# A change to a kernel

A Trainium2 kernel in raw Bass. Each change is traced through the code before it is run; then its result is given, and at the end why.

## The inputs

From the reference program:

~~~python
D_MODEL = 1024
BATCH = 1
SEQ = 256
DEPTH = 2
DEC_BATCH = 1
DEC_SEQ = 1024
PAST_LEN = 256
GRID_W = 64
N_EVEN = (DEPTH + 1) // 2
N_ODD = DEPTH // 2
A_WIDTH = D_MODEL // 2
A_GROUPS = 4
A_GROUP_DIM = A_WIDTH // A_GROUPS
CHUNK = 128
B_HEADS = 4
B_DK = (D_MODEL // 2) // B_HEADS
B_DV = (D_MODEL // 2) // B_HEADS
RET_CHUNK = 128
ROPE_BASE = 10000.0
ROPE_PAIRS_AXIS = B_DK // 4
POOL_WINDOWS = (2, 4, 8, 16)
POOL_GROUPS = len(POOL_WINDOWS)
POOL_DIM = D_MODEL // POOL_GROUPS
D_FF = 4 * D_MODEL
EPS = 1e-6
QK_W = B_HEADS * B_DK
V_W = B_HEADS * B_DV
IN_SPLITS = (A_WIDTH, 2 * A_WIDTH, 2 * A_WIDTH + QK_W, 2 * A_WIDTH + 2 * QK_W,
             2 * A_WIDTH + 2 * QK_W + V_W, 2 * A_WIDTH + 2 * QK_W + 2 * V_W)
IN_WIDTH = 2 * A_WIDTH + 2 * QK_W + 3 * V_W
OUT_WIDTH = A_WIDTH + V_W
kernel_name = "hybrid_gmlp_retention_pool_diffusion_step"
_drawn_inputs = setup_inputs
def setup_inputs(seed: int = 0) -> dict:
    key = jax.random.key(seed)
    ks = jax.random.split(key, 24)
    f32 = jnp.float32
    nrm = lambda k, shape, s: jax.random.normal(k, shape, f32) * s
    gammas = 1.0 - 2.0 ** (-5.0 - jnp.arange(B_HEADS, dtype=f32))
    decay_base = jnp.log(-jnp.log(gammas))
    return {
        "x_prompt": nrm(ks[0], (BATCH, SEQ, D_MODEL), 1.0),
        "x_sample": nrm(ks[1], (DEC_BATCH, DEC_SEQ, D_MODEL), 1.0),
        "state_ret": nrm(ks[2], (DEC_BATCH, N_EVEN, 2, B_HEADS, B_DK, B_DV), 0.5),
        "c": nrm(ks[3], (DEC_BATCH, D_MODEL), 1.0),
        "c_ctx": nrm(ks[4], (D_MODEL,), 1.0),
        "ada_w": nrm(ks[5], (DEPTH, D_MODEL, 6 * D_MODEL), 0.5 * D_MODEL ** -0.5),
        "ada_b": nrm(ks[6], (DEPTH, 6 * D_MODEL), 0.01),
        "norm_mix": 1.0 + nrm(ks[7], (DEPTH, D_MODEL), 0.05),
        "norm_mlp": 1.0 + nrm(ks[8], (DEPTH, D_MODEL), 0.05),
        "mlp_w1": nrm(ks[9], (DEPTH, D_MODEL, D_FF), D_MODEL ** -0.5),
        "mlp_w2": nrm(ks[10], (DEPTH, D_FF, D_MODEL), D_FF ** -0.5),
        "ev_w_in": nrm(ks[11], (N_EVEN, D_MODEL, IN_WIDTH), D_MODEL ** -0.5),
        "ev_w_s": nrm(ks[12], (N_EVEN, A_GROUPS, CHUNK, CHUNK), CHUNK ** -0.5),
        "ev_b_s": 1.0 + nrm(ks[13], (N_EVEN, A_GROUPS, CHUNK), 0.1),
        "ev_vnorm": 1.0 + nrm(ks[14], (N_EVEN, A_GROUPS, A_GROUP_DIM), 0.05),
        "ev_decay": decay_base[None, None, :] + nrm(ks[15], (N_EVEN, 2, B_HEADS), 0.1),
        "ev_w_out": nrm(ks[16], (N_EVEN, OUT_WIDTH, D_MODEL), OUT_WIDTH ** -0.5),
        "od_w_pool": nrm(ks[17], (N_ODD, POOL_GROUPS, POOL_DIM, POOL_DIM), POOL_DIM ** -0.5),
        "od_pool_scale": 1.0 + nrm(ks[18], (N_ODD, D_MODEL), 0.1),
        "final_norm": 1.0 + nrm(ks[19], (D_MODEL,), 0.05),
    }
def setup_inputs(seed=0):
    import zlib
    import numpy as np
    out = dict(_drawn_inputs(seed))
    spreads = {}
    factors = {'ev_b_s': 3.946,
     'ev_vnorm': 7.988,
     'state_ret': 2.749,
     'norm_mlp': 2.959,
     'od_pool_scale': 3.259}
    for name, (base, spread) in spreads.items():
        noise = np.random.default_rng([zlib.crc32(name.encode()), seed]).standard_normal(out[name].shape)
        drawn = base * np.exp(spread * noise) if base else spread * noise
        out[name] = __import__('jax').numpy.asarray(drawn.astype(out[name].dtype))
    for name, factor in factors.items():
        out[name] = (out[name] * factor).astype(out[name].dtype)
    return out
~~~

## The kernel

This version passes the check below. Parts that the changes do not touch are left out, as marked.

~~~python
import numpy as np
import concourse.bass as bass
from concourse import mybir
F32 = mybir.dt.float32
F32R = mybir.dt.float32r
ALU = mybir.AluOpType
ACT = mybir.ActivationFunctionType
P = 128
D = 1024
DT = D // P
SAMPLE, PROMPT = 1024, 256
T = SAMPLE + PROMPT
# ... lines 13 to 16 left out
F = 4096
UC = 256
NCH = F // UC
HT = UC // P
NMOD = 6 * DT
# ... lines 22 to 25 left out
TB = [(0, 512, 1), (512, 512, 1), (1024, 256, 0)]
NTB = len(TB)
# ... lines 28 to 41 left out
IN_GROUPS = [NT if tok else NTB * HT for _, _, _, tok in IN_UNITS]
# ... lines 43 to 45 left out
ADA_BATCH = NMOD // NCH
ADA_IN_UNITS = {0: 0, 3: 1, 4: 2, 5: 3, 6: 4, 7: 5, 8: 6, 9: 7}
ADA_IN = ADA_BATCH * len(ADA_IN_UNITS)
ADA_L0 = NMOD - 2 * DT
ADA_OUT_TILES = [range(n, min(n + ADA_BATCH, ADA_L0)) for n in range(ADA_IN, ADA_L0, ADA_BATCH)]
# ... lines 51 to 53 left out
OUT_TOTAL_AT = {8: 0, 14: 1, 19: 2}
# ... lines 55 to 58 left out
BATCHES_IN = len(ADA_IN_UNITS)
BATCHES_L0 = BATCHES_IN + len(ADA_OUT_TILES)
# ... lines 61 to 63 left out
END_BLOCKS = (2, 0, 1)
BY_END = [(t, d) for t in END_BLOCKS for d in range(DT)]
BY_OUT = BY_PAIR[:PAIRS * (N_OUT - 1)] + [(t, DT - HT + f) for t in END_BLOCKS for f in range(HT)]
FIRST_TILE = [0, 2, 6, NT]
# ... lines 68 to 171 left out
def after(eng, sem, n):
    if isinstance(n, int) and n <= 0:
        return
    eng.wait_ge(sem, n)
def build(nc, ctx, x_prompt, x_sample, state_ret, c, c_ctx, ada_w, ada_b, norm_mix, norm_mlp, mlp_w1, mlp_w2,
# ... lines 177 to 185 left out
    X = at("X", A_X, [P, DT, T])
# ... lines 187 to 195 left out
    ada_two = {4: X[:, :, 512:1024], 0: hL_f[:, :, 512:1024], 6: at("ada0_m", A_M, [P, DT, 2 * UC])[:, :, :], 2: hH_f[:, :, 512:1024]}
# ... lines 197 to 259 left out
    ident = csm[:, 0:P]
    edges = csm[:, P + 2:P + 66].rearrange("p (g s e) -> p g s e", g=4, s=2)
    vec = small("vec", [P, 68])
    adab = small("adab", [P, 2 * NMOD])
    sc2 = small("sc2", [P, DT, 2])
    mod = small("mod", [P, 2, NMOD, 2])
# ... lines 266 to 279 left out
    ones = small("ones", [P, P])
    r_b = [at(f"relu{i}", A_AD + 3 + 2 * i, [P, 512]) for i in range(3)]
    G_KB = {"G1": (A_X, A_X + 8), "G2": (A_X + 16, A_X + 24), "G3": (A_X + 32, A_M), "G4": (A_M + 8, A_M + 16)}
    gH = {g: at(f"{g}H", a, [P, HD, 512], F32R) for g, (a, _) in G_KB.items()}
    gL = {g: at(f"{g}L", b, [P, HD, 512], F32R) for g, (_, b) in G_KB.items()}
    gF = {g: at(f"{g}F", b, [P, HD, 512]) for g, (_, b) in G_KB.items()}
# ... lines 286 to 291 left out
    qsH = [at(f"qsH{c}", a, [P, 4, 512], F32R) for c, (a, _) in enumerate(SUM_KB)]
    qsL = [at(f"qsL{c}", b, [P, 4, 512], F32R) for c, (_, b) in enumerate(SUM_KB)]
    qsF = [at(f"qsF{c}", b, [P, 4, 512]) for c, (_, b) in enumerate(SUM_KB)]
# ... lines 295 to 299 left out
    ada_st = [at("ada_st_in", A_AD, [P, DT, ADA_BATCH * P]), at("ada_st_mlp", A_E, [P, DT, ADA_BATCH * P])]
    ada_acc = [at("ada_acc_in", A_V + 8, [P, ADA_BATCH, 2, P]), at("ada_acc_mlp", A_AD, [P, ADA_BATCH, 2, P])]
    kx = [at(f"kx{i}", A_V + 4 * i, [P, 2, HEADS, P]) for i in range(2)]
    gt = [at(f"gt{i}", A_V + 4 * i, [P, 2, 2, UC]) for i in range(2)]
    S = [[at("SF0", A_AD, [P, HEADS, P]), at("SF1", A_AD + 2, [P, HEADS, P])],
         [at("SB0", A_M + 18, [P, HEADS, P]), at("SB1", A_V + 8, [P, HEADS, P])]]
    state_slot = [at(f"state_slot{n}", (A_L + 4 * (n - 2) if n < 7 else A_H), [P, 2, HEADS, P]) for n in range(2, SLOT_END)]
    assert base + off[0] * KB <= nc.sbuf_usable_end, (base + off[0] * KB, nc.sbuf_usable_end)
# ... lines 308 to 314 stand in the diff
    g_dram = nc.dram_tensor("gate_spill", [4, P, NT, UC], F32, kind="Internal").ap()
    m_dram = nc.dram_tensor("mid_spill", [NSUP, len(PIECES), P, 2, 512], F32, kind="Internal").ap()
    ada_v = [ada_w[l].rearrange("(k p) f -> p k f", p=P) for l in range(2)]
    win_v = ev_w_in[0].rearrange("(k p) f -> p k f", p=P)
# ... lines 319 to 336 left out
    w_raw, w_hi, w_lo, a_raw, a_acc, a_mm = sem("w_raw"), sem("w_hi"), sem("w_lo"), sem("a_raw"), sem("a_acc"), sem("a_mm")
    a_col = sem("a_col")
# ... lines 339 to 342 left out
    sp_mm, t_ok, a_ok, a_hi, a_lo, a_spilled = (sem("sp_mm"), sem("t_ok"), sem("a_ok"), sem("a_hi"), sem("a_lo"),
# ... lines 344 to 377 left out
    def cols(tb):
        t0, w, _ = TB[tb]
        return slice(t0, t0 + w)
# ... lines 381 to 386 left out
    def pair_pass(out, w_hi_ap, w_lo_ap, m_hi_ap, m_lo_ap, first, last, weights_moving=False, chained=False):
        if weights_moving:
            terms = ((m_hi_ap, w_hi_ap), (m_hi_ap, w_lo_ap), (m_lo_ap, w_hi_ap))
        else:
            terms = ((w_hi_ap, m_hi_ap), (w_hi_ap, m_lo_ap), (w_lo_ap, m_hi_ap))
# ... lines 392 to 397 stand in the diff
    ROW_BANK = bank[6]
    NTH = {1: 0, 2: 1, 3: 2}
    STAT = {1: 3, 2: 9, 3: 6}
    MLP_NTH = {1: 0, 3: 1}
# ... lines 402 to 444 left out
    def sum_full(s, i, c):
        return s4[:, :] if isinstance(s, int) and s == 0 and (i, c) == (4, 0) else qsF[c][:, i - 1, :]
    def rows_of(m, i):
        return m[:, :].rearrange("p (k n) -> p k n", k=HT)[:, :, 512 * i:512 * (i + 1)]
    def slot_free(U):
# ... lines 450 to 455 left out
        if U == U_POOL:
            return (m1_mm[0], NTB * HT * NCH)
        if U == U_POOL + 1:
            return (m2_mm[0], products(0, NCH))
# ... lines 460 to 462 left out
    def _(sp):
# ... lines 464 to 483 left out
        def ada_load(batch, pr, l, col, tiles=ADA_BATCH):
            after(sp, a_acc, ADA_OPS * batch)
            sp.dma_start(ada_st[pr][:, :, 0:tiles * P], ada_v[l][:, :, bass.ds(col, tiles * P)]).then_inc(a_raw, 16)
# ... lines 487 to 500 left out
        for tb in range(NTB):
# ... lines 502 to 506 left out
            sp.dma_start(x_dram[:, :, cols(tb)], X[:, :, cols(tb)]).then_inc(x_spilled, 16)
        for v in range(N_IN):
# ... lines 509 to 511 left out
            if v in ADA_IN_UNITS:
                b = ADA_IN_UNITS[v]
                ada_load(b, 0, 0, (2 * DT + ADA_BATCH * b) * P)
# ... lines 515 to 536 left out
            if v == 10:
                sp.wait_ge(a_acc, ADA_OPS * BATCHES_IN)
# ... lines 539 to 593 left out
        for tb in range(NTB):
            sp.wait_ge(sc_mm, min(4 * (tb + 1), NT))
            sp.wait_ge(qd_ok, 2 * min(4 * (tb + 1), NT))
            sp.dma_start(X[:, :, cols(tb)], x_dram[:, :, cols(tb)]).then_inc(x_back[tb], 16)
# ... lines 598 to 633 left out
        def first_stores(s, c):
# ... lines 635 to 641 left out
            elif c == 0:
                sp.wait_ge(w_lo, U_ONE + NCH)
                sp.wait_ge(q_add, 4 * (NCH - PLAIN))
# ... lines 645 to 657 left out
        for i in range(2):
            sp.dma_start(x_dram[:, HD * i:HD * (i + 1), :], X[:, HD * i:HD * (i + 1), :]).then_inc(x_kept, 16)
# ... lines 660 to 675 left out
        for p, ds, signal in (("5", slice(0, 3), x_kept), ("6", slice(3, 4), x_kept), ("7", slice(4, 6), x_again),
# ... lines 677 to 681 left out
            sp.dma_start(X[:, ds, :], x_dram[:, ds, :]).then_inc(signal, 16)
# ... lines 683 to 686 left out
        for name in PIECES:
            sp.wait_ge(*out_done(name, (NCH if name in ("B11", "B21", "B22", "p", "T1") else NCH - 2)))
# ... lines 689 to 713 left out
    def _(act):
# ... lines 715 to 736 left out
        def evict_last(d):
            act.wait_ge(xt_mm, 2 * DT + d + 1)
            nc.scalar.activation(X[:, d, cols(2)], x_bank(2, d)[:, 0:PROMPT], ACT.Copy).then_inc(xt_act, 1)
# ... lines 740 to 760 left out
        act.dma_start(ada_rows[0:2 * NMOD, :], ada_b.rearrange("l (k p) -> (l k) p", p=P)).then_inc(const_in, 16)
# ... lines 762 to 806 left out
        G, gates = 0, 0
        for ui, (kind, half, _, tok) in enumerate(IN_UNITS):
            for g in range(IN_GROUPS[ui]):
# ... lines 810 to 825 left out
                act.wait_ge(in_mm, G // HT * HT + HT if ui == 0 else G + 1)
# ... lines 827 to 864 left out
                if kind in ("gf", "gb") and g % (NT // 2) == NT // 2 - 1:
                    act.wait_ge(in_ev, G)
# ... lines 867 to 904 left out
        def tile_sd(q, nth):
            c, j0, j1 = STAT[q], FIRST_TILE[nth], FIRST_TILE[nth + 1]
            act.wait_ge(n_sq, NT * NTH[q] + j1)
            nc.scalar.activation(ysum[:, j0:j1, c + 1], ysum[:, j0:j1, c], ACT.Sqrt, bias=eps_t[:, :], scale=1.0 / D).then_inc(n_sd, 1)
# ... lines 909 to 921 left out
        def pooled_hi(n):
            nth, g = UNITS[n]
            w, cond = TB[END_BLOCKS[nth]][1:]
            for f in range(HT):
# ... lines 926 to 928 left out
                nc.scalar.activation(pF[:, f, 0:w], bank[2 + f][:, 0:w], ACT.Identity, scale=gain[2][:, d, cond:cond + 1],
                                     bias=zt[:, d, cond:cond + 1]).then_inc(p_full, 1)
# ... lines 931 to 947 left out
        def mlp(l, ch, first=False, last=False):
# ... lines 949 to 983 left out
        def mlp_fast(l, ch):
# ... lines 985 to 993 left out
            def high(name, src=None):
                hi, _, full = hidden(name)
# ... lines 996 to 1102 left out
        def first_pass(s, c):
# ... lines 1104 to 1121 left out
            act.wait_ge(m_dve, d0 if isinstance(s, int) and c == 1 else d0 - 2)
# ... lines 1123 to 1143 left out
        def second_pass(s, plain=False):
            act.wait_ge(m2_mm[1], PER2 * s) if not isinstance(s, int) or s > 0 else act.wait_ge(m_mm, first_mm(NCH - 1) + 9)
# ... lines 1146 to 1192 left out
        act.wait_ge(m_mm, first_mm(NCH - 1) + M_AT["4"])
# ... lines 1194 to 1197 left out
        act.wait_ge(m_mm, first_mm(NCH - 1) + M_AT["3"])
# ... lines 1199 to 1217 left out
    def _(pool):
# ... lines 1219 to 1223 left out
        nc.gpsimd.memset(ones[:, :], 1.0).then_inc(fill_ok, 1)
# ... lines 1225 to 1232 left out
        for ui, (kind, half, _, tok) in enumerate(IN_UNITS):
# ... lines 1234 to 1260 left out
        for k in range(NT + 2):
# ... lines 1262 to 1267 left out
            if n >= 0:
# ... lines 1269 to 1274 left out
                nc.gpsimd.tensor_tensor(y0, y0, y1, ALU.add).then_inc(b_ok, 1)
# ... lines 1276 to 1279 left out
        def band_tables():
# ... lines 1281 to 1291 left out
            for i, c0 in enumerate((PADW, P)):
                nc.gpsimd.tensor_tensor(bandE[i][:, :, :], bandT[:, :, c0:c0 + PADW], edges[:, :, i, :], ALU.mult).then_inc(band_step, 1)
            pool.wait_ge(band_step, 15)
            nc.gpsimd.tensor_tensor(bandM[:, :, PADW:PADW + P], bandT[:, :, PADW:PADW + P],
                                    ident.unsqueeze(1).to_broadcast([P, 4, P]), ALU.subtract).then_inc(band_step, 1)
            for i, c0 in enumerate((0, P - PADW)):
                nc.gpsimd.tensor_tensor(bandE[i][:, :, :], bandE[i][:, :, :],
                                        ident[:, c0:c0 + PADW].unsqueeze(1).to_broadcast([P, 4, PADW]), ALU.subtract).then_inc(band_step, 1)
# ... lines 1300 to 1303 left out
            for i, c0 in enumerate((0, P)):
                nc.gpsimd.tensor_copy(bandS[i][:, :, c0:c0 + PADW], bandE[i][:, :, :]).then_inc(band_step, 1)
# ... lines 1306 to 1311 left out
        def mlp(l, ch, first=False, last=False):
# ... lines 1313 to 1317 left out
        def mlp_fast(l, ch):
# ... lines 1319 to 1323 left out
            nc.gpsimd.tensor_tensor(s1, a21, a22, ALU.add).then_inc(s_add[l], 1)
# ... lines 1325 to 1338 left out
        mlp(0, NCH - 1, last=True)
# ... lines 1340 to 1345 left out
        def quarter_add(full, tb, d, k):
            pool.wait_ge(h_lo, GRP * 3 if tb == 1 else GRP * 2 + DT + d + 1)
            nc.gpsimd.tensor_tensor(full[:, k, :], h_part(3, 0, d, tb).bitcast(F32), h_part(3, 1, d, tb).bitcast(F32),
                                    ALU.add).then_inc(g_add, 1)
# ... lines 1350 to 1353 left out
        def next_sums(ch, c, m0=None):
# ... lines 1355 to 1361 left out
            nc.gpsimd.tensor_tensor(f1, a21, a22, ALU.add).then_inc(q_add, 1)
# ... lines 1363 to 1374 left out
        def first_pass(s, c):
            ch = 2 * s + c
            sum1_lo(ch, 4)
            if not (isinstance(s, int) and c == 1):
# ... lines 1379 to 1384 left out
        def sum2(s, i, cs=range(2)):
            for c in cs:
# ... lines 1387 to 1390 left out
                a, b, op = {1: (a21, a22, ALU.add), 2: (f[0], a11, ALU.subtract), 3: (a11, a21, ALU.subtract),
# ... lines 1392 to 1400 left out
        def second_pass(s, plain=False):
            if not isinstance(s, int) or s > 0:
# ... lines 1403 to 1436 left out
        for i, p in ((1, "5"), (2, "6"), (3, "7")):
            pool.wait_ge(m_mm, first_mm(NCH - 1) + M_AT[p])
# ... lines 1439 to 1455 left out
    def _(dve):
        V = nc.vector
# ... lines 1458 to 1460 left out
            V.reciprocal(ysum[:, n0:n1, 2], ysum[:, n0:n1, 1]).then_inc(rstd_ok, 1)
        def gains(q):
            l, m = q // 2, q % 2
            v0 = (32 if m else 16) + DT * l
# ... lines 1465 to 1476 stand in the diff
            V.tensor_copy(X[:, d, cols(tb)], x_bank(tb, d)[:, 0:TB[tb][1]]).then_inc(xt_ev, 1)
        def pair_mods(p):
            dve.wait_ge(row_mm, p + 1)
            js = slice(2 * p, 2 * p + 2)
            V.tensor_tensor(mod[:, 0, 0:2 * DT, :].rearrange("p (s j) c -> p s j c", s=2)[:, :, js, :],
                            ADA_BANK[:, 0:4 * DT].rearrange("p (s j c) -> p s j c", s=2, c=2)[:, :, js, :],
                            adab[:, 0:2 * DT].rearrange("p (s j) -> p s j", s=2)[:, :, js].unsqueeze(3).to_broadcast([P, 2, 2, 2]),
                            ALU.add).then_inc(pair_mod if p < 3 else mod_ok, 1)
            dve.wait_ge(pair_mod, p + 1) if p < 3 else dve.wait_ge(mod_ok, 1)
            V.scalar_tensor_tensor(out=gain[0][:, js, :], in0=mod[:, 0, DT + 2 * p:DT + 2 * p + 2, :], scalar=1.0,
                                   in1=vec[:, 16 + 2 * p:18 + 2 * p].unsqueeze(2).to_broadcast([P, 2, 2]),
                                   op0=ALU.add, op1=ALU.mult).then_inc(pair_gain if p < 3 else gain_ok, 1)
            dve.wait_ge(pair_gain, p + 1) if p < 3 else dve.wait_ge(gain_ok, 1)
        def modulated(tb, d):
            w, cond = TB[tb][1:]
# ... lines 1492 to 1498 left out
            V.scalar_tensor_tensor(out=hs_b[i % 2][:, 0:w], in0=X[:, d, cols(tb)], scalar=gain[0][:, d, cond:cond + 1],
                                   in1=x_row(tb)[:, 0:w], op0=ALU.mult, op1=ALU.mult).then_inc(hs_ok, 1)
        def lower(tb, d):
            w, cond = TB[tb][1:]
            i = DT * tb + d
            dve.wait_ge(h_hi, i + 1)
            V.scalar_tensor_tensor(out=hL[:, d, cols(tb)], in0=hs_b[i % 2][:, 0:w], scalar=shift(0, d, cond),
# ... lines 1506 to 1517 stand in the diff
                acc = ada_acc[pr][:, 0:tiles, cond, :]
                src = ada_st[pr][:, k, 0:tiles * P].rearrange("p (j n) -> p j n", j=tiles)
                if k == 0:
                    V.tensor_scalar(acc, src, sc2[:, k, cond:cond + 1], None, ALU.mult).then_inc(a_acc, 1)
                else:
                    dve.wait_ge(a_acc, ADA_OPS * batch + i - 1)
                    V.scalar_tensor_tensor(out=acc, in0=src, scalar=sc2[:, k, cond:cond + 1], in1=acc,
                                           op0=ALU.mult, op1=ALU.add).then_inc(a_acc, 1)
        def update(mm, n, ev, src, gate_ap, t, d, own=None):
# ... lines 1527 to 1529 left out
            V.scalar_tensor_tensor(out=X[:, d, cols(t)], in0=src[:, 0:TB[t][1]], scalar=gate_ap, in1=X[:, d, cols(t)],
                                   op0=ALU.mult, op1=ALU.add).then_inc(ev, 1)
        def summed_unit(unit, done, first, k0, k1):
            for k in range(k0, k1):
                dve.wait_ge(ada0_in[ada0_half(unit, k)], 16)
                for c in range(2):
# ... lines 1536 to 1538 left out
                    else:
                        dve.wait_ge(done, first + 2 * k + c - 1)
                        V.scalar_tensor_tensor(out=ada_sum[unit][:, c, :], in0=ada0(unit)[:, k, :], scalar=sc2[:, k, c:c + 1],
                                               in1=ada_sum[unit][:, c, :], op0=ALU.mult, op1=ALU.add).then_inc(done, 1)
        for d in range(DT):
            x_evict(0, d)
            if d == VEC_AT:
# ... lines 1546 to 1548 left out
                V.tensor_copy(adab[:, :], bank[4][:, 0:2 * NMOD]).then_inc(vec_ev, 1)
# ... lines 1550 to 1611 left out
        for half in range(HT):
            ui = 3 + half
            b = ADA_IN_UNITS[ui]
            for g6 in range(NTB * HT):
                i, tb = NTB * HT * half + g6, g6 // HT
                g, w = HT * half + g6 % HT, TB[tb][1]
# ... lines 1618 to 1620 left out
                V.scalar_tensor_tensor(out=ga[i % 2][:, 0:w].rearrange("p (c i) -> p c i", **chunks),
# ... lines 1622 to 1624 left out
                                       op0=ALU.mult, op1=ALU.add).then_inc(t_ok, 1)
                dve.wait_ge(t_ok, i + 1)
                dve.wait_ge(in_ev, IN_CUM[ui] + g6 + 1)
# ... lines 1628 to 1631 left out
        for hd in range(2 * HEADS):
            dve.wait_ge(swap_in[hd % 2], 32 * (hd // 2 + 1))
            V.tensor_tensor(swap[hd % 2][:, :], swap[hd % 2][:, :], rope[:, 1, :], ALU.mult).then_inc(rot_s, 1)
            dve.wait_ge(rot_s, hd + 1)
            dve.wait_ge(rot_c, hd + 1)
            V.tensor_tensor(qk[:, hd, 0:SAMPLE], qk[:, hd, 0:SAMPLE], swap[hd % 2][:, :], ALU.add).then_inc(rot_ok, 1)
# ... lines 1638 to 1645 stand in the diff
        for j, st in enumerate(ADVANCE):
            for d in range(2):
                dve.wait_ge(kt_mm, 2 * j + d + 1)
                after(dve, kv_mm, 2 * (j - 2) + d + 1)
                V.tensor_tensor(kx[j % 2][:, d, :, :], bank[4 + d][:, :].rearrange("p (h e) -> p h e", h=HEADS),
                                kd[:, 4 * d:4 * d + 4].unsqueeze(2).to_broadcast([P, HEADS, P]), ALU.mult).then_inc(kx_ok, 1)
            for d in range(2):
# ... lines 1653 to 1658 left out
                for h in range(HEADS):
                    e = V.scalar_tensor_tensor(out=dst[:, h, :], in0=src[:, h, :], scalar=cd[:, 4 * d + h:4 * d + h + 1],
                                               in1=bank[6 + d][:, h * P:(h + 1) * P], op0=ALU.mult, op1=ALU.add)
# ... lines 1662 to 1704 left out
        def tile_rs(q, nth):
            c, j0, j1 = STAT[q], FIRST_TILE[nth], FIRST_TILE[nth + 1]
            dve.wait_ge(n_sd, NTB * MLP_NTH[q] + nth + 1)
            V.reciprocal(ysum[:, j0:j1, c + 2], ysum[:, j0:j1, c + 1]).then_inc(n_rs, 1)
        def norm_scaled(q, nth, d):
            tb, i = END_BLOCKS[nth], DT * nth + d
            w, cond = TB[tb][1:]
            dve.wait_ge(n_row, NTB * MLP_NTH[q] + nth + 1)
            after(dve, h_lo, GRP * TURN[q] + i - 1 if i > 1 else 0)
            V.scalar_tensor_tensor(out=XG[q][i % 2][:, 0:w], in0=X[:, d, cols(tb)], scalar=gain[q][:, d, cond:cond + 1],
                                   in1=ROW_BANK[:, 0:w], op0=ALU.mult, op1=ALU.mult).then_inc(n_xg, 1)
        def norm_lower(q, nth, d):
            tb, i = END_BLOCKS[nth], DT * nth + d
            dve.wait_ge(h_hi, GRP * TURN[q] + i + 1)
            V.scalar_tensor_tensor(out=h_part(q, 1, d, tb), in0=XG[q][i % 2][:, 0:TB[tb][1]], scalar=shift(q, d, TB[tb][2]),
                                   in1=h_part(q, 0, d, tb).bitcast(F32), op0=ALU.add, op1=ALU.subtract).then_inc(h_lo, 1)
# ... lines 1721 to 1746 left out
        def out_update(i):
# ... lines 1748 to 1750 left out
            update(out_mm, i + 1, out_ev, bank[OUT_BANK[i]], mod[:, 0, 2 * DT + d, TB[t][2]:TB[t][2] + 1], t, d)
        for i in range(PAIRS * (N_OUT - 1)):
            out_update(i)
            if i in ADA_OUT_AT:
                b, part = ADA_OUT_AT[i]
                ada_part(BATCHES_IN + b, 1, part, 4, len(ADA_OUT_TILES[b]))
# ... lines 1757 to 1759 left out
        for nth in range(NTB):
# ... lines 1761 to 1765 left out
                if (nth, d) == (0, 4):
                    out_update(PAIRS * N_OUT - 3)
                if (nth, d) == (1, 2):
                    out_update(PAIRS * N_OUT - 1)
# ... lines 1770 to 1777 stand in the diff
            V.reciprocal(ysum[:, j, 2:3], ysum[:, j, 1:2]).then_inc(yt_rstd, 1)
            if j == 0:
                dve.wait_ge(fin_in, 16)
            dve.wait_ge(yt_rstd, j + 1)
# ... lines 1782 to 1793 stand in the diff
            gains(2)
            V.tensor_tensor(gpool[:, :, :], mod[:, 1, 2 * DT:3 * DT, :], vec[:, 56:56 + DT].unsqueeze(2).to_broadcast([P, DT, 2]),
                            ALU.mult).then_inc(gain_ok, 1)
            gains(3)
            dve.wait_ge(band_mm, 1)
            for g in range(len(WINDOWS)):
                z = V.tensor_tensor(zt[:, HT * g:HT * (g + 1), :], mod[:, 1, HT * g:HT * (g + 1), :],
                                    ADA_BANK[:, BAND_COL + 2 * g:BAND_COL + 2 * g + 2].unsqueeze(1).to_broadcast([P, HT, 2]), ALU.mult)
            z.then_inc(gain_ok, 1)
            dve.wait_ge(gain_ok, 6)
        def mlp(l, ch, first=False, last=False):
# ... lines 1805 to 1811 left out
            for g in range(NTB * HT):
# ... lines 1813 to 1819 left out
                if l == 0 and g >= 2 and not first:
                    ada_part(BATCHES_L0 + ch, 1, g - 2, 4)
            hidden_lo(NTB * HT - 1)
            for i, (t, d) in enumerate(BY_END if first or last else BY_BLOCK):
                n = products(l, ch) + i
                update(m2_mm[l], n + 1, m2_ev[l], bank[2 + i % 4], mod[:, l, 5 * DT + d, TB[t][2]:TB[t][2] + 1], t, d,
                       (m2_ev[l], products(l, ch) if last else n + 1 - GRP))
                if l == 0 and first and i in ADA_FIRST_AT:
                    ada_part(BATCHES_L0, 1, ADA_FIRST_AT[i], 4)
# ... lines 1829 to 1841 left out
        def mlp_fast(l, ch):
# ... lines 1843 to 1850 left out
            def evict(n):
                t, d = FAST_TILE[n]
                own = earlier(FAST_TILE, n)
                update(m2_mm[l], p0 + n + 1, m2_ev[l], bank[FAST_BANK[n]], mod[:, l, 5 * DT + d, TB[t][2]:TB[t][2] + 1], t, d,
                       (m2_ev[l], p0 + own + 1))
            def ada(part):
                if l == 0:
                    ada_part(BATCHES_L0 + ch, 1, part, 4)
# ... lines 1859 to 1900 left out
        with dve.Fori(1, NCH - 1) as ch:
            mlp_fast(0, ch)
        mlp(0, NCH - 1, last=True)
# ... lines 1904 to 1927 left out
        def quarters():
# ... lines 1929 to 1936 left out
            for k in range(HD):
                dve.wait_ge(g_full, HD + k + 1)
                V.tensor_tensor(g2[:, k, :], g3[:, k, :], full00[:, k, :], ALU.add).then_inc(g_full, 1)
        def quarter_four(part):
            g2, g4 = gF["G2"], gF["G4"]
            for k in range(HD):
# ... lines 1943 to 1945 left out
                else:
                    V.tensor_tensor(g4[:, k, :], g4[:, k, :], h_part(3, 1, HD + k, 0).bitcast(F32), ALU.add).then_inc(g_full, 1)
# ... lines 1948 to 1967 left out
        def first_pass(s, c):
            ch = 2 * s + c
            m0, a0, d0 = first_mm(ch), first_act(ch), first_dve(ch)
            def total(name, buf, src, p, copy):
                dve.wait_ge(m_mm, m0 + M_AT[p])
                dve.wait_ge(m_act, a0 + A_AT[copy])
                V.tensor_tensor(buf[:, :], buf[:, :], src[:, :], ALU.add).then_inc(m_dve, 1)
# ... lines 1975 to 1984 left out
            if isinstance(s, int) and c == 1:
# ... lines 1986 to 1989 left out
            if not isinstance(s, int):
# ... lines 1991 to 1996 left out
        def second_pass(s, plain=False):
            for p in SEQ2:
                t, d0 = SECOND_TO[p]
                own, back = SAME_TILE[p]
                for d in range(HD):
                    if isinstance(s, int) and s == 0 and own != p and back == 1 or isinstance(s, int) and s == 0 and own == p:
# ... lines 2003 to 2010 left out
                    update(m2_mm[1], at2(s, p, d), m2_ev[1], bank[b], mod[:, 1, 5 * DT + d0 + d, TB[t][2]:TB[t][2] + 1], t, d0 + d,
                           before)
                for name, ahead in (LOW_FIRST if isinstance(s, int) and s == 0 else LOW_AFTER).get(p, ()):
# ... lines 2014 to 2039 left out
        for i, (t, d) in enumerate(BY_LAST):
            update(m2_mm[1], M2_END + i + 1, m2_ev[1], bank[LAST_BANK[i % 4]], mod[:, 1, 5 * DT + d, TB[t][2]:TB[t][2] + 1], t, d,
                   (m2_ev[1], M2_END))
            for j in END_DVE_AT.get(i, ()):
# ... lines 2044 to 2056 stand in the diff
            if tb == 1 and d < 2:
                pe.wait_ge(row_ok, 4)
            elif tb == 2 and d >= 2:
                pe.wait_ge(xt_act, d - 1)
            else:
                after(pe, xt_ev, same + 1)
            for n in range(TB[tb][1] // P):
                mm = nc.tensor.transpose(x_bank(tb, d)[:, n * P:(n + 1) * P], xtok[tb][:, n, d * P:(d + 1) * P], ident)
            mm.then_inc(xt_mm, 1)
        def mod_columns(p):
            pe.wait_ge(row_ok, p + 1)
            for i in range(4):
                j = DT * (1 - i // 2) + 2 * p + i % 2
                mm = nc.tensor.transpose(ADA_BANK[:, 2 * j:2 * j + 2], mod_rows[0:2, 512 * (p % 2) + P * i:512 * (p % 2) + P * (i + 1)],
                                         ident[0:2, 0:2])
            mm.then_inc(row_mm, 1)
        def token_scale(tb):
# ... lines 2074 to 2077 left out
            for n in range(TB[tb][1] // P):
                mm = nc.tensor.matmul(x_row(tb)[:, n * P:(n + 1) * P], ysum[:, n0 + n, 2:3].to_broadcast([P, P]), ident,
# ... lines 2080 to 2083 left out
        for d in range(DT):
            x_transposes(0, d)
            if d == VEC_AT:
                pe.wait_ge(const_in, 16 * 9)
                nc.tensor.transpose(bank[5][:, 0:68], rows[0:68, :], ident[0:68, 0:68]).then_inc(vec_mm, 1)
                nc.tensor.transpose(bank[4][:, 0:2 * NMOD], ada_rows[0:2 * NMOD, :],
                                    ident[0:2 * NMOD, 0:2 * NMOD]).then_inc(vec_mm, 1)
# ... lines 2091 to 2111 left out
        token_scale(0)
        ada_unit(1, 0)
        ada_summed(5, sum5_acc, SUM5_BASE)
        ada_unit(6, 1)
# ... lines 2116 to 2124 stand in the diff
                n = RSTEPS[st][d]
                if j == 0:
                    pe.wait_ge(rot_ok, 2 * HEADS)
                after(pe, kx_ok, 2 * (j - 1) + d + 1)
                for h in range(HEADS):
                    mm = nc.tensor.transpose(bank[4 + d][:, h * P:(h + 1) * P], qk[:, HEADS + h, n * P:(n + 1) * P], ident)
                mm.then_inc(kt_mm, 1)
        def state_values(st):
            j = ADVANCE.index(st)
            for d in range(2):
# ... lines 2135 to 2143 left out
        G = 0
        for ui, (kind, half, _, tok) in enumerate(IN_UNITS):
            pe.wait_ge(w_lo, ui + 1)
            wH, wL = (r[ui % 2][:, :].rearrange("p (k n) -> p k n", k=DT) for r in (ringH, ringL))
            if ui == 0:
                for tb in range(NTB):
                    for k in range(DT):
                        pe.wait_ge(h_lo, DT * tb + k + 1)
                        for g in range(TB[tb][0] // P, (TB[tb][0] + TB[tb][1]) // P):
                            if k == 0:
                                after(pe, in_ev, HT * (g // HT) - 6)
                            ts = slice(g * P, (g + 1) * P)
# ... lines 2156 to 2165 left out
                G = IN_GROUPS[0]
            for g in range(IN_GROUPS[ui] if ui > 0 else 0):
                tb = (0 if g < 4 else 1 if g < 8 else 2) if tok else g // HT
                after(pe, in_ev, G - 2 if G == IN_GROUPS[0] + 2 else G - 3)
                for k in range(DT):
                    if tok:
                        ts = slice(g * P, (g + 1) * P)
                        mm = pair_pass(bank[G % 4][:, 0:UC], wH[:, k, :], wL[:, k, :], hH[:, k, ts], hL[:, k, ts],
                                       k == 0, k == DT - 1, weights_moving=True)
                    else:
                        fs = slice((g % HT) * P, (g % HT + 1) * P)
                        mm = pair_pass(bank[G % 4][:, 0:TB[tb][1]], wH[:, k, fs], wL[:, k, fs], hH[:, k, cols(tb)],
                                       hL[:, k, cols(tb)], k == 0, k == DT - 1)
                mm.then_inc(in_mm, 1)
                G += 1
                if kind == "u":
                    i = NTB * HT * half + g
                    if i == 0:
# ... lines 2184 to 2189 stand in the diff
                        mm = nc.tensor.matmul(bank[4 + i % N_SP][:, n * P:(n + 1) * P], vtok[:, ch, gg * P:(gg + 1) * P],
# ... lines 2191 to 2203 stand in the diff
                    mm = nc.tensor.transpose(WS_BANK[:, g * P:(g + 1) * P], ws_raw[:, g, :], ident)
                mm.then_inc(ws_mm, 1)
        def out_product(G):
            u, g = divmod(G, NTB * HT)
            U = U_OUT + u
            wH, wL = (r[U % 2][:, :].rearrange("p (k n) -> p k n", k=DT) for r in (ringH, ringL))
            tb, fs = BY_OUT[G][0], slice((g % HT) * P, (g % HT + 1) * P)
# ... lines 2211 to 2214 left out
            after(pe, out_ev, 1 + max([i for i in range(G) if OUT_BANK[i] == OUT_BANK[G]], default=-1))
            if G < 2:
                pe.wait_ge(pt_ok, 2 * NT)
            elif G < 4:
                pe.wait_ge(yn_ok, 2 * (NT - 2) + G - 1)
            order = [4, 5, 6, 7, 0, 1, 2, 3]
            for n, k in enumerate(order):
                if G == 0 and k == 0:
                    pe.wait_ge(a_back, 16 * 2 * HEADS)
                mm = pair_pass(bank[OUT_BANK[G]][:, 0:TB[tb][1]], wH[:, k, fs], wL[:, k, fs], hH[:, k, cols(tb)],
# ... lines 2225 to 2227 left out
                norm_step(1, OUT_HOOKS.get((G, n)))
        def tile_in(q, j):
            n = END_TILES[j]
            for d in range(DT):
                mm = nc.tensor.transpose(tile_pair(q, j)[:, d * P:(d + 1) * P], X[:, d, n * P:(n + 1) * P], ident)
            mm.then_inc(n_mm, 1)
        def norm_step(q, step):
# ... lines 2235 to 2247 left out
            else:
                pe.wait_ge(n_rs, NTB * MLP_NTH[q] + j + 1)
                after(pe, n_xg, GRP * MLP_NTH[q] + DT * j)
                j0, j1, c = FIRST_TILE[j], FIRST_TILE[j + 1], STAT[q] + 2
                for i in range(j0, j1):
                    mm = nc.tensor.matmul(ROW_BANK[:, (i - j0) * P:(i - j0 + 1) * P],
                                          ysum[:, i, c:c + 1].to_broadcast([P, P]), ident, start=True, stop=True)
                mm.then_inc(n_row, 1)
        def pool_tile(j):
            nth = sum(1 for f in FIRST_TILE[1:] if f <= j)
            pe.wait_ge(m2_ev[0], products(0, NCH - 1) + DT * (nth + 1))
# ... lines 2259 to 2261 left out
            else:
                pe.wait_ge(gain_ok, 6) if j else pe.wait_ge(relu_ok[0], NTB * HT * NCH)
            tile_in(2, j)
        pe.wait_ge(in_ev, G)
        pe.wait_ge(s_ok, 2 * len(ADVANCE))
        for k in range(NT + 3):
# ... lines 2268 to 2292 left out
            if 0 <= m < NT:
                pe.wait_ge(b_ok, m + 1)
                after(pe, b_lo, m - 1)
                for h in range(HEADS):
                    mm = nc.tensor.transpose(bank[6 + m % 2][:, h * P:(h + 1) * P], yn[m % 2][:, 0, h, :], ident)
                mm.then_inc(bt_mm, 1)
            if NT - 3 <= m < NT - 1:
                out_product(m - NT + 3)
        for G in range(2, N_OUT * NTB * HT):
# ... lines 2302 to 2316 stand in the diff
        def tokens(j):
            n = LAST_TILES[j]
            pe.wait_ge(m2_ev[1], END_NEED[j])
            for i in range(j):
                if END_PAIR[i] == END_PAIR[j] and END_PAIR[j] not in END_PAIR[i + 1:j]:
                    pe.wait_ge(yt_ok, i + 1)
            for d in range(DT):
                mm = nc.tensor.transpose(pair[END_PAIR[j]][:, d * P:(d + 1) * P], X[:, d, n * P:(n + 1) * P], ident)
            mm.then_inc(yt_mm, 1)
        def mlp(l, ch, first=False, last=False):
# ... lines 2327 to 2355 left out
            for nth, tb in enumerate(blocks):
                pe.wait_ge(mid_lo[l], halves(l, ch) + HT * (nth + 1))
                for d in range(DT):
# ... lines 2359 to 2364 left out
                    if l == 0 and last:
                        if i == 14:
                            ada_of_chunk(ch, 1)
                        if i == 11:
                            ada_of_chunk(ch, 0)
                            pe.wait_ge(band_ok, 1)
                            for g in range(len(WINDOWS)):
                                mm = nc.tensor.matmul(ADA_BANK[:, BAND_COL + 2 * g:BAND_COL + 2 * g + 2], ones[:, :],
# ... lines 2373 to 2379 left out
        def mlp_fast(l, ch):
# ... lines 2381 to 2388 left out
            def second_product(n):
# ... lines 2390 to 2395 left out
                mH, mL, _ = hidden(m_name)
                pair_pass(bank[FAST_BANK[n]][:, :], wH, wL, mH, mL, p not in CHAIN, True, chained=True).then_inc(m2_mm[l], 1)
            def prompt_product(n):
# ... lines 2399 to 2401 left out
                for k in range(HT):
                    wH, wL = weight(l, f"A{1 + d // HD}{k + 1}", d % HD)
                    mH, mL, _ = hidden(f"p{k}")
# ... lines 2405 to 2437 left out
        with pe.Fori(1, NCH - 1) as ch:
            mlp_fast(0, ch)
        mlp(0, NCH - 1, last=True)
        pe.wait_ge(w_lo, U_POOL + 1)
        wH, wL = (r[U_POOL % 2][:, :].rearrange("p (k n) -> p k n", k=DT) for r in (ringH, ringL))
        def pool_band(n):
            nth, g = UNITS[n]
            tb = END_BLOCKS[nth]
            t0, w, _ = TB[tb]
            pe.wait_ge(t_lo, (2, 7, NT)[nth])
            for f in range(HT):
                d = HT * g + f
                out = bank[2 + f]
                if n == 0:
                    pe.wait_ge(m2_ev[0], products(0, NCH - 1) + 22)
# ... lines 2453 to 2472 left out
        def pool_product(n):
# ... lines 2474 to 2476 left out
            if n == 0:
                pe.wait_ge(m2_ev[0], products(0, NCH))
# ... lines 2479 to 2550 left out
        def second_pass(s):
            for p in SEQ2:
                same, back = SAME_BANK[p]
                b0 = 0 if p in ("1", "6", "7", "4") else HD
                for c in range(2):
# ... lines 2556 to 2566 left out
                    for d in range(HD):
                        if c == 0 and back == 1 and isinstance(s, int) and s == 0:
                            if p == "1" and d == 0:
                                pe.wait_ge(m_act, first_act(NCH - 1) + A_AT["B21r"])
                            if p == "1" and d == 2:
                                pe.wait_ge(m_dve, first_dve(NCH - 1) + D_AT["s12"])
# ... lines 2573 to 2659 left out
~~~

## The check

Each version is built for the chip and then run in the instruction-level simulator with its race detector on. The run must end, and the outputs must be finite and agree with the reference within bounds. A version can fail by a data race, a semaphore race, a deadlock, NaN or inf, wrong values, a read of memory that it has not written, or a refusal by the build. The simulator fills memory that was never written with NaN and refuses most reads of bytes that still belong to an earlier tile.

## Change 1, to the kernel above

~~~diff
--- before.py
+++ after.py
@@ -308,7 +308,7 @@
     pair = [nc.alloc_psum_tensor(f"bank{i}", [P, 1024], F32) for i in range(4)]
     bank = [pair[i // 2][:, 512 * (i % 2):512 * (i % 2 + 1)] for i in range(8)]
     ADA_BANK, WS_BANK = bank[7], bank[6]
-    ADA_COL0 = 4 * DT
+    ADA_SECOND = bank[5]
     x_dram = nc.dram_tensor("x_spill", [P, DT, T], F32, kind="Internal").ap()
     a_dram = nc.dram_tensor("a_spill", [2, P, HEADS, T], F32, kind="Internal").ap()
     s_dram = nc.dram_tensor("state_spill", [2, NT, P, HEADS * P], F32, kind="Internal").ap()
@@ -392,6 +392,13 @@
         for n, (a, b) in enumerate(terms):
             mm = nc.tensor.matmul(out, a, b, start=first and n == 0, stop=last and n == 2, skip_group_check=chained)
         return mm
+    def ada_tiles(b):
+        return (2 * DT + ADA_BATCH * b, ADA_BATCH) if b < BATCHES_IN else (2 * DT + ADA_OUT_TILES[b - BATCHES_IN][0],
+                                                                          len(ADA_OUT_TILES[b - BATCHES_IN]))
+    def ada_turned(tiles, cond):
+        if 2 * tiles * P <= 512:
+            return ADA_BANK[:, cond * tiles * P:(cond + 1) * tiles * P]
+        return (ADA_BANK, ADA_SECOND)[cond][:, 0:tiles * P]
     TURN = {0: 0, 1: 1, 3: 2}
     def shift(q, d, cond):
         return mod[:, q // 2, 3 * DT * (q % 2) + d, cond:cond + 1]
@@ -1465,12 +1472,19 @@
             V.scalar_tensor_tensor(out=gain[q][:, :, :], in0=mod[:, l, 3 * DT * m + DT:3 * DT * m + 2 * DT, :], scalar=1.0,
                                    in1=vec[:, v0:v0 + DT].unsqueeze(2).to_broadcast([P, DT, 2]),
                                    op0=ALU.add, op1=ALU.mult).then_inc(gain_ok, 1)
-        def mods(l, j0, j1, col, nth, copies=2):
-            V.tensor_tensor(mod[:, l, j0:j1, :],
-                            ADA_BANK[:, col:col + 2 * copies * (j1 - j0)].rearrange("p (j c r) -> p j c r", c=2, r=copies)[:, :, :, 0],
+        def mods(l, j0, j1, nth):
+            dve.wait_ge(a_col, 2 * (BATCHES_IN if nth == 2 else BATCHES_L0))
+            V.tensor_tensor(mod[:, l, j0:j1, :], mod[:, l, j0:j1, :],
                             adab[:, NMOD * l + j0:NMOD * l + j1].unsqueeze(2).to_broadcast([P, j1 - j0, 2]),
                             ALU.add).then_inc(mod_ok, 1)
             dve.wait_ge(mod_ok, nth)
+        def batch_columns(b):
+            j0, tiles = ada_tiles(b)
+            for cond in range(2):
+                dve.wait_ge(a_mm, 2 * b + cond + 1)
+                V.tensor_reduce(out=mod[:, 0, j0:j0 + tiles, cond],
+                                in_=ada_turned(tiles, cond).rearrange("p (j n) -> p j n", j=tiles),
+                                op=ALU.add, axis=mybir.AxisListType.X).then_inc(a_col, 1)
         def x_evict(tb, d):
             i = DT * tb + d
             dve.wait_ge(xt_mm, i + 1)
@@ -1506,12 +1520,11 @@
                                    in1=hH[:, d, cols(tb)].bitcast(F32), op0=ALU.add, op1=ALU.subtract).then_inc(h_lo, 1)
         def ada_part(batch, pr, part, parts, tiles=ADA_BATCH):
             if part == 0:
+                if isinstance(batch, int) and 0 < batch < BATCHES_L0 and batch != BATCHES_IN:
+                    batch_columns(batch - 1)
                 dve.wait_ge(a_raw, 16 * (batch + 1))
-                if isinstance(batch, int) and batch <= BATCHES_L0:
-                    after(dve, a_mm, batch)
-                else:
-                    dve.wait_ge(a_mm, 2 * batch - BATCHES_L0)
-                    dve.wait_ge(a_col, 2 * batch - 2 * BATCHES_L0)
+                after(dve, a_mm, 2 * batch)
+                after(dve, a_col, 2 * batch)
             per = ADA_OPS // parts
             for i in range(per * part, per * (part + 1)):
                 k, cond = divmod(i, 2)
@@ -1638,8 +1651,8 @@
             if hd % 2 == 1:
                 ada_batch(3 + hd // 2)
         ada_batch(BATCHES_IN - 1)
-        dve.wait_ge(a_mm, BATCHES_IN)
-        mods(0, 2 * DT, 5 * DT, ADA_COL0, 2)
+        batch_columns(BATCHES_IN - 1)
+        mods(0, 2 * DT, 5 * DT, 2)
         gains(1)
         dve.wait_ge(dec_tab, 5)
         dve.wait_ge(state_in, 32)
@@ -1770,8 +1783,8 @@
             norm_lower(1, nth, DT - 1)
             if nth == 0:
                 out_update(PAIRS * N_OUT - 2)
-        dve.wait_ge(a_mm, BATCHES_L0)
-        mods(0, 5 * DT, NMOD, ADA_COL0 + 4 * 3 * DT, 3)
+        batch_columns(BATCHES_L0 - 1)
+        mods(0, 5 * DT, NMOD, 3)
         def finish(j):
             n = LAST_TILES[j]
             dve.wait_ge(yt_sd, j + 1)
@@ -1782,12 +1795,12 @@
             V.scalar_tensor_tensor(out=ytok[n][:, :], in0=pair[END_PAIR[j]][:, :], scalar=ysum[:, j, 2:3], in1=fin[:, :],
                                    op0=ALU.mult, op1=ALU.mult).then_inc(yt_ok, 1)
         def ada_columns(ch, cond):
-            dve.wait_ge(a_mm, BATCHES_L0 + 2 * ch + cond + 1)
+            dve.wait_ge(a_mm, 2 * BATCHES_L0 + 2 * ch + cond + 1)
             js = slice(ADA_BATCH * ch, ADA_BATCH * (ch + 1)) if isinstance(ch, int) else bass.ds(ADA_BATCH * ch, ADA_BATCH)
             V.tensor_reduce(out=mod[:, 1, js, cond], in_=ADA_BANK[:, 0:ADA_BATCH * P].rearrange("p (j n) -> p j n", j=ADA_BATCH),
                             op=ALU.add, axis=mybir.AxisListType.X).then_inc(a_col, 1)
         def pool_mods():
-            dve.wait_ge(a_col, 2 * NCH)
+            dve.wait_ge(a_col, 2 * BATCHES_L0 + 2 * NCH)
             V.tensor_tensor(mod[:, 1, :, :], mod[:, 1, :, :], adab[:, NMOD:2 * NMOD].unsqueeze(2).to_broadcast([P, NMOD, 2]),
                             ALU.add).then_inc(mod_ok, 1)
             dve.wait_ge(mod_ok, 4)
@@ -2044,13 +2057,14 @@
                 finish(j)
     @block.tensor
     def _(pe):
-        def ada_total(batch, tiles, pr, col):
+        def ada_total(batch, pr):
             pe.wait_ge(a_acc, ADA_OPS * (batch + 1))
-            for j in range(tiles):
-                for i in range(2):
-                    mm = nc.tensor.matmul(ADA_BANK[:, col(4 * j + 2 * i)], ada_acc[pr][:, j, i, :], ones[:, 0:2], start=True,
-                                          stop=True)
-            mm.then_inc(a_mm, 1)
+            after(pe, a_col, 2 * batch)
+            _, tiles = ada_tiles(batch)
+            for cond in range(2):
+                for j in range(tiles):
+                    mm = nc.tensor.transpose(ada_turned(tiles, cond)[:, j * P:(j + 1) * P], ada_acc[pr][:, j, cond, :], ident)
+                mm.then_inc(a_mm, 1)
         def x_transposes(tb, d):
             pe.wait_ge(x_loaded[tb], 16)
             same = DT * tb + d - (4 if tb == 0 else 2)
@@ -2116,9 +2130,6 @@
         ada_unit(2)
         ada_unit(3, 2)
         ada_summed(7, sum7_acc, SUM7_BASE)
-        def ada_in_total(b):
-            c0 = ADA_COL0 + 4 * ADA_BATCH * b
-            ada_total(b, ADA_BATCH, 0, lambda i: slice(c0 + i, c0 + i + 2))
         def state_keys(st):
             j = ADVANCE.index(st)
             for d in range(2):
@@ -2184,6 +2195,8 @@
                         pe.wait_ge(v_norm, NT)
                         pe.wait_ge(ws_ev, 1)
                     after(pe, t_ok, i + 1 - N_SP)
+                    if half == 1 and g == 1:
+                        pe.wait_ge(a_col, 2 * (ADA_IN_UNITS[ui - 1] + 1))
                     for n in range(TB[tb][1] // P):
                         ch = TB[tb][0] // P + n
                         gg = HT * half + g % HT
@@ -2191,13 +2204,16 @@
                                               wsT[:, gg, :], start=True, stop=True)
                     mm.then_inc(sp_mm, 1)
                     if half == 1 and g == 0:
-                        ada_in_total(ADA_IN_UNITS[ui - 1])
+                        pe.wait_ge(t_ok, i - 1)
+                        ada_total(ADA_IN_UNITS[ui - 1], 0)
                 if ui in R_UNITS and g % 2 == 1 and g // 2 < len(R_UNITS[ui]) and R_UNITS[ui][g // 2] in ADVANCE:
                     state_keys(R_UNITS[ui][g // 2])
                 if ui in R_UNITS and g % 2 == 0 and g > 0 and g // 2 - 1 < len(R_UNITS[ui]) and R_UNITS[ui][g // 2 - 1] in ADVANCE:
                     state_values(R_UNITS[ui][g // 2 - 1])
             if ui - 1 in ADA_IN_UNITS and not (kind == "u" and half == 1):
-                ada_in_total(ADA_IN_UNITS[ui - 1])
+                if ui == 5:
+                    pe.wait_ge(t_ok, 2 * NTB * HT - 1)
+                ada_total(ADA_IN_UNITS[ui - 1], 0)
             if ui == 1:
                 pe.wait_ge(ws_in, 32)
                 for g in range(4):
@@ -2302,15 +2318,13 @@
             if G > 2:
                 out_product(G)
             if G in OUT_TOTAL_AT:
-                b = OUT_TOTAL_AT[G]
-                c1 = ADA_COL0 + 4 * ADA_OUT_TILES[b][0]
-                ada_total(BATCHES_IN + b, len(ADA_OUT_TILES[b]), 1, lambda i: slice(c1 + i, c1 + i + 2))
+                ada_total(BATCHES_IN + OUT_TOTAL_AT[G], 1)
         def ada_of_chunk(ch, cond):
             if cond == 0:
                 pe.wait_ge(a_acc, ADA_OPS * (BATCHES_L0 + ch + 1))
                 pe.wait_ge(mod_ok, 3)
             else:
-                pe.wait_ge(a_col, 2 * ch + 1)
+                pe.wait_ge(a_col, 2 * BATCHES_L0 + 2 * ch + 1)
             for j in range(ADA_BATCH):
                 mm = nc.tensor.transpose(ADA_BANK[:, j * P:(j + 1) * P], ada_acc[1][:, j, cond, :], ident)
             mm.then_inc(a_mm, 1)
~~~

### Trace

1. Inventory in diff order.
 - `ADA_COL0` goes; `ADA_SECOND = bank[5]` is added.
 - `ada_tiles(b)` gives tile start and count. `ada_turned(tiles, cond)` picks PSUM: bank 7 and bank 5, or bank 7 only.
 - `mods` adds the bias in place in `mod` and waits on `a_col`. `batch_columns(b)` reduces PSUM into `mod[:, 0]`, waits on `a_mm`, and increments `a_col` twice.
 - `ada_part` calls `batch_columns(batch - 1)` and has new `a_mm`/`a_col` waits.
 - The two `mods` calls each gain a `batch_columns` in front, for batches 7 and 10.
 - `ada_columns` and `pool_mods` have rebased counts.
 - `ada_total` uses transposes, two `a_mm` per batch, and an `a_col` wait.
 - The spatial loop gains `a_col` and `t_ok` waits, and the tail of unit 5 gains a `t_ok` wait.
 - The `OUT_TOTAL_AT` call is shortened, and `ada_of_chunk` is rebased.

2. Constants. `NMOD` = 48 and `ADA_BATCH` = 3. Eight batches in the in phase give `BATCHES_IN` = 8 and `ADA_IN` = 24. `ADA_L0` = 32, so the out tiles are 24-26, 27-29, 30-31 and `BATCHES_L0` = 11. `ada_tiles` gives 16..39 for b 0..7, then 40-42, 43-45, 46-47. This fills 2*DT to NMOD without a gap, and every element of `mod` that `mods` reads is written first.

3. Shapes. Three tiles: 2*3*128 = 768 > 512, so cond 0 takes bank 7 columns 0-383 and cond 1 takes bank 5 columns 0-383. Two tiles: 512 columns, both conds in bank 7. Each output stays inside one bank. VectorE may read PSUM, and the reduce has the form `ada_columns` uses. The fp32 transposes put their output in PSUM, as they must.

4. Counts. Batch b raises `a_mm` to 2b+2. `ada_part` for batch 1 waits `a_mm` 2 and `a_col` 2, which `batch_columns(0)` supplies. At batch 8 the call is skipped, and `batch_columns(7)` stands before `mods(..., 2)`, so `a_col` is 16. At batch 11 it is 22, after `batch_columns(10)`. In the loop, chunk ch waits 22+2ch on both; `ada_columns` waits 22+2ch+cond+1; `pool_mods` waits 22+32 = 54. All agree. `mods` waits 16 and 22 on `a_col` before its in-place read, so the same-engine read after write is covered.

5. Bank 7 columns 0-31 still hold what `pair_mods` reads. Can `ada_total(0)`, at the tail of unit 1, overwrite them early? Unit 0 waits `h_lo` up to 24, and the last `lower` follows the gains built from those columns. The DVE reads are complete by then.

6. Batch 10 puts both conds in bank 7. After cond 0, `a_mm` reaches 21, and a reduce could then read bank 7 while cond 1 is being written: a bank conflict by quadrant. But `batch_columns(10)` comes after `out_update(PAIRS * N_OUT - 1)`, which waits `out_mm` 24. PE issues out product 23 after the total at G = 19, and the Trainium skill's TensorE page says matmuls complete in program order. Cond 1 has landed by then.

7. Bank 5 against the spatial products, `bank[4 + i % N_SP]`. `N_SP` is in a left-out line. At unit 4, g = 0, i = 6, PE waits `t_ok` 5 and then writes bank 5. With three banks, i = 4 was the last in bank 5 and is evicted. At g = 1, i = 7 goes to bank 5 after `a_col` 4. At unit 5, `t_ok` 11 covers i = 10, the last in bank 5. The numbers fit three banks.

8. Can `a_col` 4 at i = 7 deadlock? `batch_columns(1)` runs at part 0 of batch 2 on DVE, inside the half = 1 loop. If that part comes after g6 = 0, it is met; if it needs i = 7 first, both engines stop. The call is in lines 1628 to 1631, left out, so no verdict is drawn from it.

9. Bank 5 against the out products: `OUT_BANK` is left out. The y banks of retention are free by G = 8, since PE waited `b_ok` 10. The rest is undecided.

10. Bank 5 against `state_keys`, which writes `bank[4 + d]`, so d = 1 is bank 5. When is batch 7's cond 1 read from there? `batch_columns(BATCHES_IN - 1)` runs on DVE after `a_mm` 16. PE raises that at the tail of unit 10 and carries on. The values of a step need `kx`, which DVE makes only after batch 7, so the first keys should follow that total.

11. What does the first `state_keys` (j = 0) wait for? `pe.wait_ge(rot_ok, 2 * HEADS)`, 8, and `after(pe, kx_ok, 2 * (j - 1) + d + 1)`, which for j = 0 is -1 and 0, so nothing. `rot_ok` 8 is incremented at hd = 7, before `ada_batch(6)`, `ada_batch(7)` and the reduce. It therefore precedes the read and says nothing of it. The function has no `a_col` wait.

12. Does another PE wait stand in between? `ada_total(7)` waits `a_col` 14, which covers batch 6 only. The group products wait `w_lo` and `in_ev`. On DVE the printed line after `batch_columns(7)` is `mods`, then gains and the `kx` loop, and none of these increments `in_ev` or `w_lo`. The first PE wait that would cover the read is `kx_ok`, which comes later. Before the change this batch lay in bank 7 only, and the state values that reuse bank 7 need `kx`, made after `mods`. Bank 5 has no such chain.

13. So `nc.tensor.transpose(bank[4 + d]...)` at d = 1 writes bank 5 columns 0-511 while the reduce of columns 0-383 may still be reading. Time usually separates them, since DVE is quick here, so values would likely be right; a detector that follows semaphores finds no order.

14. Weighing: steps 2 to 6 close. The unordered write to bank 5 by the first state keys against the cond 1 reduce of batch 7 stands on printed lines. The left-out waits of step 8 could bring a deadlock earlier, but nothing shown makes it certain. The version is expected to fail with a data race on PSUM bank 5.

Verdict before the run: it fails with a data race (chance of passing: 27 in 100).

### Result

The version failed with a data race.

~~~text
PsumBankConflict: PSUM bank conflict (core 0): PE WRITE(bank2) and the earlier DVE READ(bank2) both use PSUM bank 5, partitions 0-31, and nothing orders them: the earlier instruction is DVE instruction #253 and engine PE is only synchronized with DVE instructions through #249.
Prior Instruction I-3971 : DVE TensorReduce wait:S[a_mm]>=2 out=[dt.float32@mod_165_set+33:[[192, 128], [2, 3]]] in=[dt.float32@bank2_set+512:[[1024, 128], [128, 3], [1, 128]]] op=AluOpType.add axis=AxisListType.X  update:S[a_col]++1
Current Instruction I-7923 :  PE Matmult out=[dt.float32@bank2_set+512:[[1024, 128], [1, 128]]] in=[dt.float32@wsT_85_set+128:[[512, 128], [1, 128]], dt.float32@vtok_74_set+128:[[5120, 128], [1, 128]]] start_tensor_calc=True stop_tensor_calc=True tile_size=(128, 128) tile_position=(0, 0) 
~~~

## Trying a fix

PE's Matmult writes bank 5 (`bank2` + 512) from `wsT` + 128 and `vtok` + 128: gate group 1, chunk 0, so the spatial product with half = 0, g = 1, i = 1. The earlier DVE TensorReduce, #253, waits `a_mm` >= 2 and writes `mod` + 33, which is tile 16, cond 1: batch 0. PE knows DVE only through #249. `ada_turned` put cond 1 in `ADA_SECOND`, and the new `a_col` wait guards only `half == 1 and g == 1`. For i = 1, `after(pe, t_ok, i + 1 - N_SP)` likely waits for nothing. A repair must hold i = 1 until `a_col` is 2. A wait at i = 0 could deadlock if the read follows that eviction. Steps 10 to 13 found the same slip in `state_keys`; its first call needs `a_col` 16.

~~~diff
--- before.py
+++ after.py
@@ -2137,4 +2137,5 @@
                 if j == 0:
                     pe.wait_ge(rot_ok, 2 * HEADS)
+                    pe.wait_ge(a_col, 2 * BATCHES_IN)
                 after(pe, kx_ok, 2 * (j - 1) + d + 1)
                 for h in range(HEADS):
@@ -2196,6 +2197,6 @@
                         pe.wait_ge(ws_ev, 1)
                     after(pe, t_ok, i + 1 - N_SP)
-                    if half == 1 and g == 1:
-                        pe.wait_ge(a_col, 2 * (ADA_IN_UNITS[ui - 1] + 1))
+                    if g == 1:
+                        pe.wait_ge(a_col, 2 * ADA_IN_UNITS[ui])
                     for n in range(TB[tb][1] // P):
                         ch = TB[tb][0] // P + n
~~~

Unit 3 now waits `a_col` 2 and unit 4 still waits 4. The reduce ran before the i = 1 write, and DVE is in order, so it needs no later product: no deadlock there. The keys wait for 16, which DVE reaches without `kt_mm`, provided the first keys follow the total of batch 7, as the `kx_ok` chain implies. The main remaining risk is bank 5 at G = 8 and 14, where `OUT_BANK` and the retention banks are left out. Chance of passing: 66 in 100.

The patched version passed the check.

The pass confirms that unit 3 can wait for `a_col` 2 without a deadlock, and shows no conflict on bank 5 at `G` = 8 or 14; the patched version was not run on a chip. It cures the fault and keeps the split over two banks. The `state_keys` wait was not tested alone; placed before the matmuls of d = 0, it also holds back bank 4, which needs no such order. The `t_ok` wait at i = 1 certainly waits for nothing: the message puts that product in bank 5, so `N_SP` is at least 2 and `i + 1 - N_SP` is at most 0. That `state_keys` has the same slip is not shown, since no run stopped there and the argument rests partly on left-out lines.

## Why change 1 failed

The rule is the message's, and the Trainium skill's PSUM page agrees: a TensorE write and a VectorE read of one bank and quadrant at once raise `PSUM_COLLISION` and spoil the read. Before the change the totals lay in `ADA_BANK`, bank 7, apart from the spatial banks, so the spatial products needed no order against their reads. A run on a chip would be harmed whenever the two overlap, or the write lands first.

The trace in hindsight. The outcome was reached by another access: steps 10 to 13 blame `state_keys` against batch 7's reduce, while the message names a spatial product against batch 0's.

Step 7 ran the right pair of buffers but only for i = 4, 6, 7 and 10; "The numbers fit three banks" left out i = 1 of `half` 0, which had no `a_col` wait. Step 5 followed batch 0 only in bank 7. Step 14's ranking is thus wrong: the first conflict comes in the spatial products, before any state keys.

No run stopped at the race that steps 10 to 13 argue for, so whether it was real stays open; `R_UNITS` and other PE waits are left out. The patched version adds `pe.wait_ge(a_col, 2 * BATCHES_IN)` there, which orders that read before the first keys in any case. Steps 8 and 9 rested on left-out lines; the pass, with both places kept, closes them for the simulator.

To carry over. When data that one engine reads from PSUM is moved into a bank that other work rotates through, list every access to that bank by another engine, from the first index of the first pass, and find what orders each against the read. That may be a wait on the reader's semaphore or a chain of waits that includes it, and one such wait covers every later access in the same engine's queue.
